# A change to a kernel

A Trainium2 kernel in raw Bass. Each change is traced through the code before it is run; then its result is given, and at the end why.

## The inputs

From the reference program:

~~~python
D_MODEL = 1024
BATCH = 1
SEQ = 1024
DEPTH = 1
DEC_BATCH = 1
DEC_SEQ = 64
PAST_LEN = 512
CHUNK = 64
D_LRU = 512
N_LRU_HEADS = 8
LRU_HEAD_DIM = D_LRU // N_LRU_HEADS
CONV_WIDTH = 4
LRU_C = 8.0
D_S5 = 512
S5_GROUP = 16
N_S5_GROUPS = D_S5 // S5_GROUP
S5_STATE = 64
D_MIX = D_LRU + D_S5
D_IN = 2 * D_LRU + D_S5
PEER_HEADS = 8
PEER_NKEYS = 128
PEER_EXPERTS = PEER_NKEYS * PEER_NKEYS
PEER_DQ = 256
PEER_TOPK = 16
PEER_BLOCK = 256
EPS = 1e-6
kernel_name = "hybrid_rglru_s5_peer_stream_step"
~~~

The reference program's inputs, by name, type and shape:

~~~text
x_prompt: float32 [1, 1024, 1024]
x_sample: float32 [1, 64, 1024]
cache_conv: float32 [1, 1, 3, 512]
state_lru: float32 [1, 1, 512]
state_s5_re: float32 [1, 1, 32, 64]
state_s5_im: float32 [1, 1, 32, 64]
c_prompt: float32 [1, 1024]
c_sample: float32 [1, 1024]
w_ada: float32 [1, 1024, 6144]
b_ada: float32 [1, 6144]
norm1: float32 [1, 1024]
norm2: float32 [1, 1024]
w_in: float32 [1, 1024, 1536]
conv_w: float32 [1, 4, 512]
conv_b: float32 [1, 512]
lru_wa: float32 [1, 8, 64, 64]
lru_ba: float32 [1, 512]
lru_wx: float32 [1, 8, 64, 64]
lru_bx: float32 [1, 512]
lru_lam: float32 [1, 512]
s5_a_re: float32 [1, 32, 64]
s5_a_im: float32 [1, 32, 64]
s5_log_dt: float32 [1, 32]
s5_b_re: float32 [1, 32, 64, 16]
s5_b_im: float32 [1, 32, 64, 16]
s5_c_re: float32 [1, 32, 16, 64]
s5_c_im: float32 [1, 32, 16, 64]
s5_d: float32 [1, 512]
s5_w_glu: float32 [1, 512, 512]
s5_b_glu: float32 [1, 512]
gn_lru: float32 [1, 512]
gn_s5: float32 [1, 512]
w_out: float32 [1, 1024, 1024]
peer_wq: float32 [1, 1024, 2048]
peer_keys: float32 [1, 8, 2, 128, 128]
peer_u: float32 [1, 16384, 1024]
peer_v: float32 [1, 16384, 1024]
norm_f: float32 [1024]
~~~

## The kernel

This version passes the check below. Parts that the changes do not touch are left out, as marked.

~~~python
from contextlib import ExitStack
import concourse.bass as bass
from concourse import mybir
F32 = mybir.dt.float32
F32R = mybir.dt.float32r
U32 = mybir.dt.uint32
ALU = mybir.AluOpType
ACT = mybir.ActivationFunctionType
AX = mybir.AxisListType
P = 128
DM = 1024
DK = DM // P
SEQ, DSEQ = 1024, 64
NT = SEQ + DSEQ
L = 8
NC, NCS = SEQ // L, DSEQ // L
DL = 512
ML = DL // P
DIN = 3 * DL
CW = 4
LRU_C = 8.0
G, GS, SP = 32, 16, 64
PAIRS = G // 2
HEADS, TOPK, NKEYS = 8, 16, 128
NTILE = 9
EPS = 1e-6
SLOTS = NC + 1 + NCS + 1
SFLAT = PAIRS * SLOTS
CHUNKS = [(0, 3, 384), (3, 3, 384), (6, 2, 320)]
NS = 4
NSC = NS * P
ND = NT - NSC
NB = ND // 64
DCHUNKS = [(0, 5, 320), (5, 4, 256)]
NROWS = P * P
STEPS = NS * P // 8
TWO_PI = 6.283185307179586
MAGIC = 12582912.0
NEG = -3.0e38
NLINK = 20
NCAND = 4 * 16 + 12 * 4
PACK = {}
# ... lines 43 to 49 left out
NPACK = _at
ARENA = 49936
PRM = 49936
W1 = NC + 1 + NCS
NMOD = 32
X0, HT, WZ, WU = 0, 9216, 17920, 26112
WADA = (9216, 13312, 30208, 34304)
OC, K0, XR, TMP1152, JUNK0, BADA = 38400, 43008, 43008, 43008, 44160, 47360
BBW, PWW, PWR, DDG, TMP256 = 48112, 48624, 48912, 49168, 49680
EE, XRTMP, UT_, US_, U8_ = 0, 4416, 30464, 34848, 26112
VV, T1, T2, MD = (4416, 6624), 35360, 43008, 45216
XAP, XAS, XC, GA, TT = 26112, 8832, 0, 43760, 26112
RG, IG, TG, HS, YL = 9216, 13568, 17920, 0, 17920
WGLU, MODB = 22272, (35360, 36384, 24320)
GYT, YS5, SQ = 26112, 34848, (9216, 13568)
WOUT, X1, MT, JUNK3 = (4416, 39200), 22272, 31488, 32512
G1B, G2B = 43760, 45808
XN2, H2T = 0, 9216
IALL, PICK, WQ, KEYS, QT, SB, WK = 17920, 21376, 27136, 31232, 33280, 35456, 37760
CAND, CW2, D1, D0 = 38016, 40320, 42624, 44928
TURN = (4608, 5632, 6656, 7680, 23296, 24320, 47232, 48256)
HHI, HLO, RING, UR, UH, YSP, GATE, UVI, HROW = 0, 4608, 9216, 17408, 19456, 21504, 25600, 26112, 27136
PQ, CB, ITR = 9216, 31232, 47616
YB, WR, CBD, VR = 31232, 35840, 40448, 42752
XL, NF, JUNK4, G2L = 0, 17408, 18432, 19456
def trunk(nc, A, O):
    with ExitStack() as ctx:
        def sb(name, shape, dt=F32):
            return ctx.enter_context(nc.sbuf_tensor(name, shape, dt))
        def sem(name):
            return ctx.enter_context(nc.semaphore(name))
        base = nc.sbuf_base
        base += -base % 32
        arena = sb("arena", [P, ARENA + NPACK])
        def placed(name, off, n):
            return nc.alloc_sbuf_tensor_at(name, [P, n], F32, offset=base + 4 * off)
# ... lines 86 to 93 left out
        def rounded(name, off, n):
            return nc.alloc_sbuf_tensor_at(name, [P, n], F32R, offset=base + 4 * off)
# ... lines 96 to 98 left out
        ident = sb("ident", [P, P])
# ... lines 100 to 111 left out
        ps = [ctx.enter_context(nc.psum_tensor(f"ps{i}", [P, 512], F32)) for i in range(8)]
        coef = nc.dram_tensor("coef_dram", (64, P, NB, 2, 64), F32, kind="Internal").ap()
        u_table = nc.dram_tensor("u_table", (NROWS, DM), F32, kind="Internal").ap()
        k0d = nc.dram_tensor("k0_dram", (GS, 4096), F32, kind="Internal").ap()
        yd = nc.dram_tensor("y_dram", (8, GS, 4, L, W1), F32, kind="Internal").ap()
        g2d = nc.dram_tensor("g2_dram", (P, DM), F32, kind="Internal").ap()
        x1d = nc.dram_tensor("x1_dram", (P, 9216), F32, kind="Internal").ap()
        def ar(off, n, parts=P):
            return arena[0:parts, off:off + n]
        def seg(buf, off, n, parts=P):
            return buf[0:parts, off:off + n]
        def par(name, parts=P):
            return prm[0:parts, PACK[name][0]:PACK[name][1]]
        ddg = ar(DDG, DL, GS)
        tmp256 = ar(TMP256, 256)
        bb = ar(BBW, 512).rearrange("p (r n) -> p r n", r=2)
# ... lines 128 to 141 left out
        def iall(a, n, t0, nt, h):
            v = ar(IALL + 1152 * a + P * t0, P * nt, n).rearrange("p (t j) -> p t j", t=nt)
            return v[:, :, bass.ds(TOPK * h, TOPK)]
        def itc(a, b, n, k):
            return ar(ITR + ND * a, ND)[:, bass.ds(64 * b + n, k)]
# ... lines 147 to 149 left out
        def slot(n):
            return seg(ring_buf, 1024 * n, 1024)
        S = {}
        def s(name):
            if name not in S:
                S[name] = sem(name)
            return S[name]
        plan, where = [], {}
        def jobs(stage, n, who):
            for i in range(n):
                where[stage, i] = len(plan)
                plan.append(who(i) if callable(who) else who)
        jobs("biasT", 1, "dve")
        jobs("mod", 1, "dve")
        jobs("k0", 8, "act")
        jobs("h1T", 24, lambda i: "act" if i % 2 else "dve")
        jobs("us", 9, "act")
        jobs("rt", 8, "act")
        jobs("ug", 11, "act")
        jobs("v", 16, "dve")
        jobs("z", 24, "act")
        jobs("gate", 24, "act")
        jobs("y", 12, "act")
        jobs("modB", 1, "dve")
        jobs("g1", 6, "act")
        jobs("glu", 12, "act")
        jobs("rms", 1, "dve")
        jobs("mix", 36, "dve")
        jobs("h2T", 24, lambda i: "act" if i % 2 else "dve")
        n_stage = {}
# ... lines 180 to 182 left out
        bank_full = s("bank_full")
        def empties(upto, e):
            return sum(p == e for p in plan[:upto])
        def bank_for(pe, stage, i):
            j = where[stage, i]
            if j >= 8:
                pe.wait_ge(emptied[plan[j - 8]], empties(j - 7, plan[j - 8]))
            return ps[j % 8]
        def filled(eng, stage, i):
            j = where[stage, i]
            eng.wait_ge(bank_full, j + 1)
            return ps[j % 8]
        def stage_emptied(eng, stage, n=None):
            upto = where[stage, (n or n_stage[stage]) - 1] + 1
            for e in ("act", "dve"):
                if empties(upto, e):
                    eng.wait_ge(emptied[e], empties(upto, e))
        block = ctx.enter_context(nc.Block())
        def group(q, e):
            return 8 * (q // 2) + 2 * e + q % 2
        def y_groups(q):
            return [2 * n + q // 6 for n in range(3 * (q % 6), min(3 * (q % 6) + 3, PAIRS))]
        ut = ar(UT_, G * W1).rearrange("p (g n) -> p g n", g=G)
        def cols(t):
            return (t * P, P) if t < 8 else (SEQ, DSEQ)
        def modulated(eng, who, stage, dst, sc, sh):
            for j in range(8):
                for q in range(3):
                    if plan[where[stage, 3 * j + q]] != who:
                        continue
                    b = filled(eng, stage, 3 * j + q)
                    width, g = (512, 0) if q < 2 else (DSEQ, 1)
                    at = NT * j + 512 * q
                    out = dst[:, at:at + width] if dst is h2_buf else ar(dst + at, width)
                    if who == "act":
                        nc.scalar.activation(out, b[:, 0:width], ACT.Identity, bias=mcol[:, sh + j, g:g + 1],
                                scale=sc[:, j, g:g + 1]).then_inc(emptied["act"], 1)
                    else:
                        nc.vector.tensor_scalar(out, b[:, 0:width], sc[:, j, g:g + 1], mcol[:, sh + j, g:g + 1],
                                                ALU.mult, ALU.add).then_inc(emptied["dve"], 1)
        @block.sync
        def _(sp):
            def load(dst, src, name, n=16):
                sp.dma_start(dst, src).then_inc(s(name), n)
            load(prm[:, :], A["pack"], "params_in")
            load(ar(BADA, P, 48), A["b_ada"][0].rearrange("(j p) -> j p", p=P), "b_ada_in")
            load(ddg, A["ddiag"], "params_in")
            wv = A["w_ada"].rearrange("(k p) n -> p k n", p=P)
            wi = A["w_in"].rearrange("(k p) n -> p k n", p=P)
            for n in range(4):
                load(ar(WADA[n], 4096).rearrange("p (k n) -> p k n", k=8), wv[:, :, 512 * n:512 * n + 512],
                     f"w_ada_in{n}")
                if n == 0:
                    load(ar(X0, 8192).rearrange("p (k d) -> p k d", k=8), A["xp"], "x_in")
                    load(ar(X0 + 8192, 1024, DSEQ), A["xs"], "x_in")
            load(ar(WU, 4096).rearrange("p (k n) -> p k n", k=8), wi[:, :, 1024:1536], "w_us_in")
            load(ar(WZ, 8192).rearrange("p (k n) -> p k n", k=8), wi[:, :, 0:1024], "w_z_in")
            sp.wait_ge(s("k0_ready"), 1)
            sp.dma_start(k0d, ar(K0, 4096, GS)).then_inc(s("k0_out"), 16)
            stage_emptied(sp, "us")
            sp.wait_ge(s("u8_zero"), 1)
            for k in range(L):
                load(ar(U8_, 4096, NCS + 1).rearrange("p (g k i) -> p k g i", g=G, k=L)[1:NCS + 1, k],
                     ar(US_, 512)[8 * k:8 * k + 8, :].rearrange("p (g i) -> p g i", g=G), "u8_in")
            with nc.allow_non_contiguous_dma(reason="last rows of a channel-major buffer"):
                stage_emptied(sp, "z", 12)
                for m in range(ML):
                    sp.dma_start(O["conv_p"][:, m, :], ar(XAP + 1027 * m + 1024, 3)).then_inc(s("states_out"), 16)
                    sp.dma_start(O["conv_s"][:, m, :], ar(XAS + 67 * m + 64, 3)).then_inc(s("states_out"), 16)
            def load_mod(n):
                load(ar(MODB[n % 3], 1024).rearrange("p (k n) -> p k n", k=8),
                     wv[:, :, 2048 + P * n:2048 + P * n + P], f"w_ada_in{n % 3}")
            sp.wait_ge(s("state_ready"), 1)
            load_mod(0)
            load_mod(1)
            sp.wait_ge(s("k0_out"), 16)
            sp.wait_ge(s("t_zeroed"), 1)
            tv = ar(TT, 4096).rearrange("p (g n) -> p g n", g=G)
            kv = k0d.rearrange("p (g n) -> p g n", g=G)
            for j in range(L):
                load(tv[GS * j:GS * j + GS, :, GS * j:P], kv[:, :, 0:P - GS * j], "toeplitz_in")
            sp.wait_ge(bank_full, where["z", 23] + 1)
            load_mod(2)
            load(ar(WGLU, 2048).rearrange("p (k n) -> p k n", k=4), A["w_glu"].rearrange("(k p) n -> p k n", p=P),
                 "w_glu_in")
            for n in range(3, NMOD):
                sp.wait_ge(s("mod_done"), n - 2)
                load_mod(n)
            stage_emptied(sp, "y")
            sp.wait_ge(s("fin_ready"), 2)
            sp.dma_start(O["fin"], fin[:, :]).then_inc(s("states_out"), 16)
            for half in range(2):
                load(ar(WOUT[half], 4096).rearrange("p (k n) -> p k n", k=4),
                     A["w_out"][512 * half:512 * half + 512].rearrange("(k p) n -> p k n", p=P), "w_out_in")
            stage_emptied(sp, "g1")
            sp.dma_start(g2d, ar(G2B, 1024)).then_inc(s("g2_out"), 16)
            sp.wait_ge(s("ys5_ready"), 1)
            load(ar(X1, 8192).rearrange("p (k d) -> p k d", k=8), A["xp"], "x_again_in")
# ... lines 281 to 313 left out
            def store_block(b, buf):
                sp.wait_ge(s("c_moved"), 16 * b + 16)
                sp.dma_start(coef[:, :, bass.ds(b, 1), :, :].rearrange("g p b e n -> p g (b e n)"),
                             ar(CB + 8192 * buf, 8192).rearrange("p (g n) -> p g n", g=64)).then_inc(
                    s(f"coef_out{buf}"), 16)
# ... lines 319 to 329 left out
            def load_u(t, e):
                sp.wait_ge(s("s_bank_full"), 4 * t + 2 * e - 2)
                load(seg(u_in_buf, 1024 * e, 1024), A["ut"][bass.ds(2 * t + e, 1)].rearrange("t p n -> (t p) n"),
                     f"u_in{e}")
            def load_c(t, u):
                load(seg(c_in_buf, 1152 * u, 1152), coef[bass.ds(t, 1)].rearrange("t p b e n -> (t p) (b e n)"),
                     f"c_in{u}")
            def load_v(t, r):
                load(seg(v_in_buf, 2048 * r, 2048), A["vt"][bass.ds(t, 1)].rearrange("t p n -> (t p) n"), f"v_in{r}")
            def load_step(t, r, first=False):
                load_u(t, 0)
                sp.wait_ge(s("w_weighed"), 4 * t - 4)
                load_c(t, r % 2)
                load_u(t, 1)
                if not first:
                    sp.wait_ge(s("v_bank_full"), 8 * t - 8 * (r % 2) - 16)
                load_v(t, r)
# ... lines 347 to 384 left out
                def lk(ins):
                    cnt[0] += 1
                    ins.then_inc(s("decode_chain"), 1)
                    pool.wait_ge(s("decode_chain"), 11 * h + cnt[0])
# ... lines 389 to 422 left out
            def u_rest_of(t, e):
                o = 1024 * e
                pool.wait_ge(s(f"u_hi_ready{e}"), t + 1)
                nc.gpsimd.tensor_tensor(u_lo[:, o:o + 1024], seg(u_in_buf, o, 1024),
                                        u_hi[:, o:o + 1024].bitcast(F32), ALU.subtract).then_inc(
                    s(f"u_lo_ready{e}"), 1)
            def u_rest(t):
                for e in range(2):
                    u_rest_of(t, e)
# ... lines 432 to 434 left out
            def gather(n, table, at):
                nc.gpsimd.indirect_dma_start(
                    out=slot(n), out_offset=None, in_=table,
                    in_offset=bass.IndirectOffsetOnAxis(ap=uvi[:, at:at + 1], axis=0)).then_inc(s(f"ring_in{n}"), 16)
            def u_row(g, p):
                if 8 * g + p >= 4:
                    pool.wait_ge(s("u_rows_done"), 8 * g + p - 3)
                gather(2 * (p % 4), u_table, 16 * g + p)
            def v_row(g, p):
                if 8 * g + p >= 4:
                    pool.wait_ge(s("v_rows_done"), 8 * g + p - 3)
                gather(2 * (p % 4) + 1, v_table, 16 * g + 8 + p)
# ... lines 447 to 457 left out
        def _(pe):
            mm = nc.tensor.matmul
            full = lambda ins: ins.then_inc(bank_full, 1)
            pe.wait_ge(s("csil_ready"), 1)
            cs = csil[:, :].rearrange("p (k s) -> p k s", s=2)
# ... lines 463 to 469 left out
                w = ar(WADA[n], 4096).rearrange("p (k n) -> p k n", k=8)
                for j in range(4):
                    for k in range(8):
                        last = mm(b[:, 8 * n + 2 * j:8 * n + 2 * j + 2], w[:, k, P * j:P * j + P], cs[:, k, :],
                                  start=k == 0, stop=k == 7)
            full(last)
            pe.wait_ge(s("oc_ready1"), 1)
            oc = [ar(OC + 2304 * r, 2304).rearrange("p (a n) -> p a n", a=PAIRS) for r in range(2)]
            for q in range(8):
                b = bank_for(pe, "k0", q)
                for e in range(4):
                    g = group(q, e)
                    lo, pair = 64 * (g % 2), g // 2
                    for r in range(2):
                        last = mm(b[0:GS, P * e:P * e + P],
                                  bb[lo:lo + 64, r, GS * pair:GS * pair + GS], oc[r][lo:lo + 64, pair, 0:P],
                                  start=r == 0, stop=r == 1)
                full(last)
            def turn(stage, nd, src, srcs):
                for j in range(nd):
                    for q in range(3):
                        b = bank_for(pe, stage, 3 * j + q)
                        if q < 2:
                            for t in range(4):
                                last = nc.tensor.transpose(b[:, P * t:P * t + P], src(4 * q + t, j), ident[:, :])
                        else:
                            last = nc.tensor.transpose(b[:, 0:DSEQ], srcs(j), ident[0:DSEQ, 0:DSEQ])
                        full(last)
# ... lines 498 to 509 left out
            pe.wait_ge(s("xr_ready"), 1)
            for q in range(8):
                b = bank_for(pe, "rt", q)
                for n in range(4):
                    last = nc.tensor.transpose(b[:, P * n:P * n + P], ar(XR + 512 * q + P * n, P), ident[:, :])
                full(last)
            stage_emptied(pe, "us")
            pe.wait_ge(s("u8_in"), 16 * L)
            u8 = ar(U8_, 4096, NCS + 1).rearrange("p (g n) -> p g n", g=G)
            for q in range(11):
                b = bank_for(pe, "ug", q)
                for n, g in enumerate(range(3 * q, min(3 * q + 3, G))):
                    nc.tensor.transpose(b[:, W1 * n:W1 * n + P], ut[:, g, 0:P], ident[:, :])
                    last = nc.tensor.transpose(b[:, W1 * n + P:W1 * n + W1], u8[:, g], ident[0:NCS + 1, 0:NCS + 1])
# ... lines 524 to 527 left out
            for a in range(PAIRS):
# ... lines 529 to 533 left out
                full(last)
            pe.wait_ge(s("w_z_in"), 16)
            w = ar(WZ, 8192).rearrange("p (k n) -> p k n", k=8)
            for m in range(8):
# ... lines 538 to 559 left out
                    out = b[:, W1 * n:W1 * n + W1]
                    mm(out, tt[:, g, :], ut[:, g, :], start=True, stop=False)
                    for r in range(2):
                        last = mm(out, oc[r][lo:lo + 64, pair, GS:GS + P], st[r][lo:lo + 64, pair, 0:W1],
                                  start=False, stop=r == 1)
                full(last)
            b = bank_for(pe, "modB", 0)
            for n in range(NMOD):
                pe.wait_ge(s(f"w_ada_in{n % 3}"), 16 * (n // 3 + 2))
                w = ar(MODB[n % 3], 1024).rearrange("p (k n) -> p k n", k=8)
                for k in range(8):
                    last = mm(b[:, 2 * n:2 * n + 2], w[:, k, :], cs[:, k, :], start=k == 0, stop=k == 7)
                if n < NMOD - 1:
                    last.then_inc(s("mod_done"), 1)
            full(last)
            stage_emptied(pe, "modB")
            for q in range(6):
                b = bank_for(pe, "g1", q)
                for n in range(4):
                    j = (16 if q < 4 else 40) + 4 * (q % 2) + n
                    g = q // 2 % 2
                    last = mm(b[:, P * n:P * n + P], mcol[:, j, g:g + 1].to_broadcast([P, P]), ident[:, :],
# ... lines 582 to 619 left out
            def query(hd, hb, i, c, chunks, first=False):
                w = seg(wq_buf, 2048 * hb + 1024 * c, 1024).rearrange("p (k n) -> p k n", k=8)
                if c == 0 and 0 in chunks:
                    pe.wait_ge(s(f"wq_in{hb}"), 16 * i + 16)
                for q in chunks:
                    k0, nk, width = CHUNKS[q]
                    if not (first and c == 0):
                        pe.wait_ge(s("q_moved"), 3 * (2 * hd + c) + q - 2)
                    for k in range(8):
                        last = mm(ps[q][:, 0:width], w[:, k, :], h2[:, k, P * k0:P * k0 + width],
                                  start=k == 0, stop=k == 7)
                    last.then_inc(s("q_full"), 1)
            def key_scores(hd, c, first=False):
                if c == 0:
                    pe.wait_ge(s("kbuf_ready"), hd + 1)
                pe.wait_ge(s("q_moved"), 3 * (2 * hd + c) + 3)
                if not (first and c == 0):
                    pe.wait_ge(s("s_moved"), 2 * hd + c)
                for t in range(NTILE):
                    c0, n = cols(t)
                    last = mm(ps[3 + t // 4][0:n, P * (t % 4):P * (t % 4) + P], ar(QT + NT * c + c0, n),
                              kbuf[:, c, :], start=True, stop=True)
                last.then_inc(s("s_full"), 1)
            def turn_tiles(hd, rs, first=False):
                for r in rs:
                    pe.wait_ge(s(f"ut_in{r % 8}"), 32 * hd + 16 * (r // 8) + 16)
                    for half in range(2):
                        if not (first and r == 0):
                            pe.wait_ge(s("ut_moved"), 32 * hd + 2 * r + half - 1)
                        for k in range(4):
                            last = nc.tensor.transpose(ps[6 + half][:, P * k:P * k + P],
                                                       seg(turn_buf[r % 8], 512 * half + P * k, P), ident[:, :])
                        last.then_inc(s("ut_full"), 1)
# ... lines 653 to 694 left out
            def coef_block(b, first):
                for g in range(8):
                    pe.wait_ge(s("rows_ready"), 8 * b + g + 1)
                    if g % 2:
                        pe.wait_ge(s("i1_rows_ready"), 4 * b + g // 2 + 1)
                    if not (first and g < 4):
                        pe.wait_ge(s("c_moved"), 16 * b + 2 * g - 6)
                    for j in range(8):
                        bank = ps[2 * (g % 4) + j // 4][:, :].rearrange("p (i n) -> p n i", n=4)
                        last = mm(bank[:, j % 4, :], ar(PQ + 2048 * (g % 4) + P * j, P),
                                  ar(PQ + 2048 * (g % 4) + 1024 + P * j, P), start=True, stop=True)
                    last.then_inc(s("c_full"), 1)
# ... lines 707 to 728 left out
            def values(g, wp, m, first=False):
                d, (c0, nb, width) = m // 2, DCHUNKS[m % 2]
                if not (first and m < 4):
                    pe.wait_ge(s("y_added"), 16 * g + m - 3)
                for n in range(4):
                    r, e = 2 * wp + n // 2, n % 2
                    ow = 2304 * wp + 1152 * (n // 2) + ND * e + 64 * c0
                    last = mm(ps[4 + m % 4][:, 0:width], seg(v_in_buf, 2048 * r + 1024 * e + P * d, P),
                              seg(w_in_buf, ow, width), start=n == 0, stop=n == 3)
                last.then_inc(s("v_bank_full"), 1)
            def turn_step(k, r, first=False):
                wp, u = 1 - r // 2, r % 2
                g = 2 * k + (r // 2 - 1)
                for j in range(4):
                    scores(4 * k + r, j)
                    if u == 0 and j == 0:
                        for n in range(2):
                            pe.wait_ge(s(f"v_in{2 * wp + n}"), 16 * k + 16 * (r // 2))
                        pe.wait_ge(s("w_weighed"), 16 * k + 8 * (r // 2))
                    for m in (8 * u + 2 * j, 8 * u + 2 * j + 1):
                        values(g, wp, m, first)
# ... lines 750 to 774 left out
        def _(act):
            av = nc.scalar.activation
            done = lambda ins: ins.then_inc(emptied["act"], 1)
            act.wait_ge(s("params_in"), 32)
            av(csil[:, :], par("cT"), ACT.Sigmoid).then_inc(s("csig_ready"), 1)
# ... lines 780 to 792 left out
            for t in range(NTILE):
                n = cols(t)[1]
                if t:
                    act.wait_ge(s("ssq1"), t)
                av(ar(JUNK0, 1024, n), ar(X0 + 1024 * t, 1024, n), ACT.Square, accum_out=ssq[0:n, t:t + 1]).then_inc(
                    s("ssq1"), 1)
            act.wait_ge(s("mean_squares_ready"), 2)
            av(ssq[:, 18:26], ssq[:, 9:17], ACT.Sqrt).then_inc(s("roots_ready"), 1)
            av(ssq[0:DSEQ, 26:27], ssq[0:DSEQ, 17:18], ACT.Sqrt).then_inc(s("roots_ready"), 1)
            act.wait_ge(s("ssq1"), NTILE)
            for q in range(8):
                b = filled(act, "k0", q)
                k0 = group(q, 0)
                done(nc.scalar.copy(ar(K0, 4096, GS).rearrange("p (g n) -> p g n", g=G)[:, k0:k0 + 7:2, :],
                                    b[0:GS, :].rearrange("p (g n) -> p g n", g=4)))
            act.wait_ge(s("a1_ready"), 1)
            modulated(act, "act", "h1T", HT, a1, 0)
            for t in range(NTILE):
                b = filled(act, "us", t)
                n = cols(t)[1]
                if t < 8:
                    done(nc.scalar.copy(ut[:, :, 0:P].rearrange("p g (k i) -> p k g i", k=L)[:, t],
                                        b[:, :].rearrange("p (g i) -> p g i", g=G)))
                else:
                    done(nc.scalar.copy(ar(US_, 512, n), b[0:n, :]))
            for q in range(8):
                b = filled(act, "rt", q)
                done(nc.scalar.copy(ar(XR + 512 * q, 512), b[:, :]))
            for q in range(11):
                b = filled(act, "ug", q)
                n = W1 * (min(3 * q + 3, G) - 3 * q)
                done(nc.scalar.copy(ar(UT_ + 3 * W1 * q, n), b[:, 0:n]))
            act.wait_ge(s("xa_clear"), 2 * ML)
            for m in range(4):
                for q, (k0, nk, width) in enumerate(CHUNKS):
# ... lines 828 to 852 left out
            act.wait_ge(s("lam_ready"), 1)
            act.wait_ge(emptied["act"], empties(where["gate", 23] + 1, "act"))
            for m in range(ML):
                av(ar(TG + NT * m, NT), ar(RG + NT * m, NT), ACT.Tanh, scale=lrc[:, 20 + m:21 + m]).then_inc(
# ... lines 857 to 863 left out
            for q in range(12):
                b = filled(act, "y", q)
                gs = y_groups(q)
                done(av(ut[:, gs[0]:gs[-1] + 1:2, :], b[:, 0:W1 * len(gs)].rearrange("p (g n) -> p g n", n=W1),
                        ACT.Gelu_apprx_tanh))
            act.wait_ge(emptied["act"], empties(where["y", 11] + 1, "act"))
            for k in range(L):
                act.dma_start(yd.rearrange("m i j k n -> i j m k n")[:, :, :, k],
                              ut[GS * k:GS * k + GS].rearrange("p (j m) n -> p j m n", m=8)).then_inc(s("y_stored"), 16)
            act.wait_ge(s("y_stored"), 16 * L)
            gy = ar(GYT, 4352).rearrange("p (j n) -> p j n", j=4)
            yv = yd.rearrange("m i j k n -> (m i) j k n")
            with nc.allow_non_contiguous_dma(reason="eight columns of each group"):
                for j in range(4):
                    act.dma_start(gy[:, j, 0:SEQ].rearrange("p (k c) -> p k c", k=L), yv[:, j, :, 0:P]).then_inc(
                        s("gy_in"), 16)
                    act.dma_start(gy[:, j, SEQ:NT].rearrange("p (k c) -> p k c", k=L), yv[:, j, :, P + 1:W1]).then_inc(
                        s("gy_in"), 16)
            act.wait_ge(s("yl_ready"), 1)
            for q in range(6):
                b = filled(act, "g1", q)
                done(nc.scalar.copy(ar(G1B + 512 * q if q < 4 else G2B + 512 * (q - 4), 512), b[:, :]))
            for m in range(ML):
                for q, (k0, nk, width) in enumerate(CHUNKS):
                    b = filled(act, "glu", 3 * m + q)
                    done(av(ar(YS5 + NT * m + P * k0, width), b[:, 0:width], ACT.Sigmoid, bias=par("bglu")[:, m:m + 1]))
            av(ar(SQ[0], 4352), ar(YL, 4352), ACT.Square).then_inc(s("sq_ready"), 1)
            act.wait_ge(s("ys5_ready"), 1)
            av(ar(SQ[1], 4352), ar(YS5, 4352), ACT.Square).then_inc(s("sq_ready"), 1)
            act.wait_ge(s("mean_squares_ready"), 4)
            av(ssq[:, 0:16], ssq[:, 18:34], ACT.Sqrt).then_inc(s("roots_ready"), 1)
            av(ssq[0:DSEQ, 16:18], ssq[0:DSEQ, 34:36], ACT.Sqrt).then_inc(s("roots_ready"), 1)
            for t in range(NTILE):
# ... lines 897 to 900 left out
                else:
                    act.wait_ge(s("ssq1"), NTILE)
                av(ar(JUNK3, 1024, n), ar(X1 + 1024 * t, 1024, n), ACT.Square, accum_out=rms3[0:n, t:t + 1]).then_inc(
                    s("ssq3"), 1)
# ... lines 905 to 910 left out
            def softmax_exp(h):
                act.wait_ge(s("softmax_in"), h + 1)
                av(smx[:, 0:8, :], smx[:, 0:8, :], ACT.Exp)
                av(smx[0:DSEQ, 8, :], smx[0:DSEQ, 8, :], ACT.Exp).then_inc(s("softmax_exp"), 1)
            def table_moves(h, rs):
                for r in rs:
                    for half in range(2):
                        act.wait_ge(s("ut_full"), 32 * h + 2 * r + half + 1)
                        nc.scalar.copy(seg(turn_buf[r % 8], 512 * half, 512), ps[6 + half][:, :]).then_inc(
                            s("ut_moved"), 1)
            def head_moves(h, first):
                if not first:
                    act.wait_ge(s("s_full"), 2 * h)
                nc.scalar.copy(ar(WK, 256), ar(KEYS, 2048)[:, bass.ds(256 * h, 256)]).then_inc(s("kbuf_ready"), 1)
                def q_moves(c, qs):
                    for q in qs:
                        act.wait_ge(s("q_full"), 3 * (2 * h + c) + q + 1)
                        width = CHUNKS[q][2]
                        nc.scalar.copy(ar(QT + NT * c + 384 * q, width), ps[q][:, 0:width]).then_inc(s("q_moved"), 1)
                def s_moves(c):
                    act.wait_ge(s("s_full"), 2 * h + c + 1)
                    if not first:
                        act.wait_ge(s("scores_read"), 2 * h + c - 1)
                    for half in range(2):
                        nc.scalar.copy(ar(SB + 1152 * c + 512 * half, 512), ps[3 + half][:, :])
                    nc.scalar.copy(ar(SB + 1152 * c + 1024, P, DSEQ), ps[5][0:DSEQ, 0:P]).then_inc(s("s_moved"), 1)
                q_moves(0, (0, 1, 2))
                table_moves(h, range(0, 4))
# ... lines 939 to 954 left out
            for n in range(2 * NS):
                act.wait_ge(s("rows_full"), n + 1)
                nc.scalar.copy(seg(h_rows, 512 * n, 512), ps[n][:, :]).then_inc(s("h_rows_ready"), 1)
            softmax_exp(HEADS - 1)
            for b in range(8):
                act.wait_ge(s(f"table_out{b}"), 16 * 16)
            for a in range(3):
                for q in range(2):
                    act.wait_ge(s("picksT_full"), 2 * a + q + 1)
                    width = (512, DSEQ)[q]
                    nc.scalar.copy(ar(ITR + ND * a + 512 * q, width), ps[2 * a + q][:, 0:width]).then_inc(
                        s("picksT_moved"), 1)
            act.wait_ge(s("picksT_moved"), 6)
            act.wait_ge(s("h_split"), 2)
            def u_first(t, e):
                act.wait_ge(s(f"u_in{e}"), 16 * t + 16)
                nc.scalar.copy(u_hi[:, 1024 * e:1024 * e + 1024], seg(u_in_buf, 1024 * e, 1024)).then_inc(
                    s(f"u_hi_ready{e}"), 1)
            def first_rows(b, g):
                at = PQ + 2048 * (g % 4)
                for j in range(8):
                    last = av(ar(at + P * j, P), iota[:, :], ACT.Square, scale=-1.0, bias=itc(0, b, 8 * g + j, 1))
                last.then_inc(s("i1_squares_ready"), 1)
                act.wait_ge(s("i1_squares_ready"), 4 * b + g // 2 + 1)
                rows = ar(at, 1024)
                av(rows, rows, ACT.Relu, scale=-1.0, bias=ones[:, :]).then_inc(s("i1_rows_ready"), 1)
# ... lines 981 to 1046 left out
        def _(dve):
            V = nc.vector
            chain = [0]
            def link(ins):
                chain[0] += 1
                ins.then_inc(s("dve_chain"), 1)
                dve.wait_ge(s("dve_chain"), chain[0])
            def tt(o, a, b, op):
                return V.tensor_tensor(o, a, b, op)
            def ts(o, a, x, y, op0, op1=None):
                return V.tensor_scalar(o, a, x, y, op0, op1) if op1 is not None else V.tensor_scalar(o, a, x, None, op0)
            done = lambda ins: ins.then_inc(emptied["dve"], 1)
            C = lambda i: s5c[:, i, :]
# ... lines 1060 to 1113 left out
            def b3(v, shape):
                return v.unsqueeze(2).to_broadcast(shape)
            def cmul(o_re, o_im, a_re, a_im, b_re, b_im, t1, neg=False, flag=None):
                tt(o_re, a_re, b_re, ALU.mult)
                link(tt(t1, a_im, b_im, ALU.mult))
                link(tt(o_re, o_re, t1, ALU.subtract))
                tt(o_im, a_im, b_re, ALU.mult)
                link(tt(t1, a_re, b_im, ALU.mult))
                if neg:
                    last = V.scalar_tensor_tensor(out=o_im, in0=o_im, scalar=-1.0, in1=t1, op0=ALU.mult,
                                                  op1=ALU.subtract)
                else:
                    last = tt(o_im, o_im, t1, ALU.add)
                if flag:
                    last.then_inc(s(flag), 1)
                    dve.wait_ge(s(flag), 1)
                else:
                    link(last)
# ... lines 1132 to 1146 left out
            def rnorm(src, mid, root, n8, ns, width, nth):
                ts(mid[:, 0:n8], src[:, 0:n8], 1.0 / width, EPS, ALU.mult, ALU.add).then_inc(s("mean_squares_ready"), 1)
                ts(mid[0:DSEQ, n8:n8 + ns], src[0:DSEQ, n8:n8 + ns], 1.0 / width, EPS, ALU.mult, ALU.add).then_inc(
                    s("mean_squares_ready"), 1)
                dve.wait_ge(s("roots_ready"), 2 * nth)
                link(V.reciprocal(root[:, 0:n8], root[:, 0:n8]))
                link(V.reciprocal(root[0:DSEQ, n8:n8 + ns], root[0:DSEQ, n8:n8 + ns]))
# ... lines 1154 to 1168 left out
            link(tt(dd, dd, ident[0:GS, 0:GS].unsqueeze(1).to_broadcast([GS, G, GS]), ALU.mult))
            dve.wait_ge(s("ssq1"), NTILE)
            rnorm(ssq[:, 0:9], ssq[:, 9:18], ssq[:, 18:27], 8, 1, DM, 1)
            for t in range(NTILE):
                n = cols(t)[1]
                x = ar(X0 + 1024 * t, 1024, n)
                ts(x, x, ssq[0:n, 18 + t:19 + t], None, ALU.mult).then_inc(s("xn_ready"), 1)
            def mod_columns(stage, j0, nj):
                b = filled(dve, stage, 0)
                m = mcol[:, j0:j0 + nj, :]
                dve.wait_ge(emptied["dve"], empties(where[stage, 0], "dve"))
                done(tt(m, b[:, 0:2 * nj].rearrange("p (j s) -> p j s", s=2), m, ALU.add))
                dve.wait_ge(emptied["dve"], empties(where[stage, 0] + 1, "dve"))
            def one_plus(dst, sc0, norm, name):
                link(ts(dst[:, :, :], mcol[:, sc0:sc0 + 8, :], 1.0, None, ALU.add))
                tt(dst[:, :, :], dst[:, :, :], par(norm).unsqueeze(2).to_broadcast([P, 8, 2]), ALU.mult).then_inc(
                    s(name), 1)
            mod_columns("mod", 0, 16)
            one_plus(a1, 8, "norm1", "a1_ready")
            dve.wait_ge(s("a1_ready"), 1)
            modulated(dve, "dve", "h1T", HT, a1, 0)
            stage_emptied(dve, "k0")
            kb = ar(K0, 4096, GS).rearrange("p (g n) -> p g n", g=G)[:, :, 0:GS]
            tt(kb, kb, dd, ALU.add).then_inc(s("k0_ready"), 1)
            stage_emptied(dve, "h1T")
            E = [ar(EE + SFLAT * r, SFLAT).rearrange("p (a n) -> p a n", a=PAIRS) for r in range(2)]
            for r, v, c in ((0, 1.0, 14), (1, 0.0, 12)):
                link(V.memset(E[r][:, :, 0:1], v))
                link(V.tensor_copy(E[r][:, :, 1], C(c)))
            dve.wait_ge(s("k0_out"), 16)
            cmul(f4(XR, 8), f4(XR + 2048, 8), dup(bb[:, 0, :], 8), dup(bb[:, 1, :], 8), pb(pwr[:, 0], 8),
                 pb(pwr[:, 1], 8), f4(XRTMP, 8), flag="xr_ready")
            for m in (1, 2, 4, 8, 16, 32, 64):
                shp = [P, PAIRS, m]
                cmul(E[0][:, :, m + 1:2 * m + 1], E[1][:, :, m + 1:2 * m + 1], E[0][:, :, 1:m + 1],
                     E[1][:, :, 1:m + 1], E[0][:, :, m:m + 1].to_broadcast(shp), E[1][:, :, m:m + 1].to_broadcast(shp),
                     ar(XRTMP, PAIRS * m).rearrange("p (a m) -> p a m", m=m))
            for r in range(2):
                link(V.tensor_copy(E[r][:, :, NC + 1:SLOTS], E[r][:, :, 0:NCS + 1]))
            vs = [ar(VV[r], SFLAT).rearrange("p (a n) -> p a n", a=PAIRS) for r in range(2)]
            for a in range(PAIRS):
                b = filled(dve, "v", a)
                for r in range(2):
                    last = V.tensor_copy(vs[r][:, a, 1:SLOTS], b[:, W1 * r:W1 * r + W1])
                done(last)
            for m in range(ML):
# ... lines 1215 to 1277 left out
                tk = lambda off, n: ar(off, n).rearrange("p (c k) -> p k c", k=L)
                ct = lambda off, n: ar(off, n).rearrange("p (k c) -> p k c", k=L)
                tt(ct(YL + o, SEQ), tk(HS + o, SEQ), tk(GA + o, SEQ), ALU.mult)
                last = tt(ct(YL + o + SEQ, DSEQ), tk(HS + o + SEQ, DSEQ), tk(GA + o + SEQ, DSEQ), ALU.mult)
            last.then_inc(s("yl_ready"), 1)
            dve.wait_ge(s("yl_ready"), 1)
            mod_columns("modB", 16, NMOD)
            one_plus(a2, 32, "norm2", "a2_ready")
            dve.wait_ge(s("gy_in"), 16 * 8)
            stage_emptied(dve, "glu")
            tt(ar(YS5, 4352), ar(YS5, 4352), ar(GYT, 4352), ALU.mult).then_inc(s("ys5_ready"), 1)
            dve.wait_ge(s("sq_ready"), 2)
            for src, name in ((YL, "gnl"), (YS5, "gns")):
# ... lines 1291 to 1302 left out
            for t in range(NTILE):
                n, g = cols(t)[1], t // 8
                for nh in range(2):
# ... lines 1306 to 1309 left out
                    done(ts(m0, b[0:n, :], rl, None, ALU.mult))
                    dve.wait_ge(emptied["dve"], empties(where["mix", 4 * t + 2 * nh] + 1, "dve"))
                    b = filled(dve, "mix", 4 * t + 2 * nh + 1)
                    done(V.scalar_tensor_tensor(out=m0, in0=b[0:n, :], scalar=rs, in1=m0, op0=ALU.mult, op1=ALU.add))
                    dve.wait_ge(emptied["dve"], empties(where["mix", 4 * t + 2 * nh + 1] + 1, "dve"))
                    link(tt(m0, m0, ar(G1B + 1024 * g + 512 * nh, 512, n), ALU.mult))
                    last = tt(m1, m1, m0, ALU.add)
# ... lines 1317 to 1331 left out
                def lk(ins):
                    cnt[0] += 1
                    ins.then_inc(s("pick_chain"), 1)
                    dve.wait_ge(s("pick_chain"), NLINK * h + cnt[0])
# ... lines 1336 to 1480 left out
            def dot(g, u, p):
                dve.wait_ge(s(f"ring_in{2 * (p % 4)}"), 32 * g + 16 * (p // 4) + 16)
                row = slot(2 * (p % 4))
                V.scalar_tensor_tensor(out=row, in0=row, scalar=1.0, in1=h_rows[:, bass.ds(1024 * tile_of[0], 1024)],
                                       op0=ALU.mult, op1=ALU.mult, accum_out=dots[:, u, p:p + 1]).then_inc(
                    s("u_rows_done"), 1)
            def weights_of(g, u):
                dve.wait_ge(s("acts_ready"), g + 1)
                tt(acts[:, u, :], acts[:, u, :], gates[:, bass.ds(8 * g, 8)], ALU.mult).then_inc(s("pick_weights"), 1)
                dve.wait_ge(s("pick_weights"), g + 1)
            def add_row(g, u, p, first=False):
                dve.wait_ge(s(f"ring_in{2 * (p % 4) + 1}"), 32 * g + 16 * (p // 4) + 16)
                if not (first and p == 0):
                    dve.wait_ge(s("v_rows_done"), 8 * g + p)
                y = y_rows[:, bass.ds(1024 * tile_of[1], 1024)]
                V.scalar_tensor_tensor(out=y, in0=slot(2 * (p % 4) + 1), scalar=acts[:, u, p:p + 1], in1=y,
                                       op0=ALU.mult, op1=ALU.add).then_inc(s("v_rows_done"), 1)
            def add_up(t, m, first=False):
                c0, nb, width = DCHUNKS[m % 2]
                dve.wait_ge(s("v_bank_full"), 16 * t + m + 1)
                if not first:
                    dve.wait_ge(s("y_added"), 16 * t + m - 15)
                y = seg(y_sum_buf, ND * (m // 2) + 64 * c0, width)
                tt(y, ps[4 + m % 4][:, 0:width], y, ALU.add).then_inc(s("y_added"), 1)
            def u_rest(t, e):
                o = 1024 * e
                dve.wait_ge(s(f"u_hi_ready{e}"), t + 1)
                tt(u_lo[:, o:o + 1024], seg(u_in_buf, o, 1024), u_hi[:, o:o + 1024].bitcast(F32),
                   ALU.subtract).then_inc(s(f"u_lo_ready{e}"), 1)
# ... lines 1510 to 1578 left out
_ROWS = {"pack": (P, NPACK), "b_ada": (2, 6 * DM), "ddiag": (GS, DL), "w_ada": (DM, 6 * DM), "xp": (P, L, DM),
         "xs": (DSEQ, DM), "w_in": (DM, DIN), "w_glu": (DL, DL), "w_out": (DM, DM), "keys": (P, 2048),
         "wq": (HEADS, P, 2048), "ut": (P, P, DM), "vt": (64, P, 2048), "norm_f": (P, DM)}
_OUTS = {"yp": (P, L, DM), "ys": (DSEQ, DM), "conv_p": (P, ML, 3), "conv_s": (P, ML, 3), "fin": (P, 72)}
def kernel(**inputs):
# ... lines 1584 to 1587 left out
    def chan(a):
        return a.reshape(a.shape[0], -1, P).transpose(2, 1, 0)
    def pairs(a):
        a = a.reshape((PAIRS, 2, SP) + a.shape[2:])
        return np.moveaxis(a, 0, 2).reshape((P, PAIRS) + a.shape[3:])
    def heads(a):
        out = np.zeros((P, ML, P), a.dtype)
        for h in range(8):
            o = 64 * (h % 2)
            out[o:o + 64, h // 2, o:o + 64] = a[h]
        return out
# ... lines 1599 to 1626 left out
    for name, shape in _ROWS.items():
        arrays[f"in_{name}"] = np.ascontiguousarray(data[name])
        assert arrays[f"in_{name}"].shape == shape, (name, arrays[f"in_{name}"].shape)
        A[name] = nc.dram_tensor(f"in_{name}", shape, F32, kind="ExternalInput").ap()
    for name, shape in _OUTS.items():
        O[name] = nc.dram_tensor(f"out_{name}", shape, F32, kind="ExternalOutput").ap()
# ... lines 1633 to 1638 left out
    def s5(o):
        return f[:, o:o + 16].reshape(2, SP, PAIRS).transpose(2, 0, 1).reshape(1, 1, G, SP)
# ... lines 1641 to 1644 left out
~~~

## The check

Each version is built for the chip and then run in the instruction-level simulator with its race detector on. The run must end, and the outputs must be finite and agree with the reference within bounds. A version can fail by a data race, a semaphore race, a deadlock, NaN or inf, wrong values, a read of memory that it has not written, or a refusal by the build. The simulator fills memory that was never written with NaN and refuses most reads of bytes that still belong to an earlier tile. The race detector takes semaphore waits and drains, with what follows from them, as order. Queue order serves between TensorE's matmuls and transposes, except in the row-tile case below; on another engine it does not order a compute instruction's write after an earlier compute instruction's read, whatever the distance. It also counts as data races, when nothing orders them, two engines on one PSUM bank and 32-partition quadrant, reads included; two matmuls from different row tiles of one tiling mode into one bank and quadrant; and two Pool instructions in which different Q7 cores both read or both write the same 16 partitions, the cores being counted from each operand's start partition. A wait on an engine's compute instruction covers its earlier compute instructions. Most reads of SBUF or PSUM bytes last written under another tensor's name are refused, padding included.

## Change 1, to the kernel above

~~~diff
--- before.py
+++ after.py
@@ -54,14 +54,14 @@
 NMOD = 32
 X0, HT, WZ, WU = 0, 9216, 17920, 26112
 WADA = (9216, 13312, 30208, 34304)
-OC, K0, XR, TMP1152, JUNK0, BADA = 38400, 43008, 43008, 43008, 44160, 47360
+OC, K0, XR, TMP1152, JUNK0, BADA = 38400, 17920, 43008, 43008, 44160, 47360
 BBW, PWW, PWR, DDG, TMP256 = 48112, 48624, 48912, 49168, 49680
 EE, XRTMP, UT_, US_, U8_ = 0, 4416, 30464, 34848, 26112
 VV, T1, T2, MD = (4416, 6624), 35360, 43008, 45216
 XAP, XAS, XC, GA, TT = 26112, 8832, 0, 43760, 26112
 RG, IG, TG, HS, YL = 9216, 13568, 17920, 0, 17920
 WGLU, MODB = 22272, (35360, 36384, 24320)
-GYT, YS5, SQ = 26112, 34848, (9216, 13568)
+MROW, GYT, YS5, SQ = 38400, 26112, 34848, (9216, 13568)
 WOUT, X1, MT, JUNK3 = (4416, 39200), 22272, 31488, 32512
 G1B, G2B = 43760, 45808
 XN2, H2T = 0, 9216
@@ -161,16 +161,17 @@
                 plan.append(who(i) if callable(who) else who)
         jobs("biasT", 1, "dve")
         jobs("mod", 1, "dve")
-        jobs("k0", 8, "act")
         jobs("h1T", 24, lambda i: "act" if i % 2 else "dve")
         jobs("us", 9, "act")
         jobs("rt", 8, "act")
+        jobs("k0", 8, "act")
         jobs("ug", 11, "act")
         jobs("v", 16, "dve")
         jobs("z", 24, "act")
         jobs("gate", 24, "act")
         jobs("y", 12, "act")
-        jobs("modB", 1, "dve")
+        jobs("modB", 8, "act")
+        jobs("modT", 1, "dve")
         jobs("g1", 6, "act")
         jobs("glu", 12, "act")
         jobs("rms", 1, "dve")
@@ -232,18 +233,21 @@
             for n in range(4):
                 load(ar(WADA[n], 4096).rearrange("p (k n) -> p k n", k=8), wv[:, :, 512 * n:512 * n + 512],
                      f"w_ada_in{n}")
-                if n == 0:
+                if n == 1:
+                    sp.wait_ge(s("w_ada_in0"), 16)
+                if n == 3:
+                    sp.wait_ge(s("w_ada_in1"), 16)
                     load(ar(X0, 8192).rearrange("p (k d) -> p k d", k=8), A["xp"], "x_in")
                     load(ar(X0 + 8192, 1024, DSEQ), A["xs"], "x_in")
             load(ar(WU, 4096).rearrange("p (k n) -> p k n", k=8), wi[:, :, 1024:1536], "w_us_in")
-            load(ar(WZ, 8192).rearrange("p (k n) -> p k n", k=8), wi[:, :, 0:1024], "w_z_in")
-            sp.wait_ge(s("k0_ready"), 1)
-            sp.dma_start(k0d, ar(K0, 4096, GS)).then_inc(s("k0_out"), 16)
             stage_emptied(sp, "us")
-            sp.wait_ge(s("u8_zero"), 1)
             for k in range(L):
                 load(ar(U8_, 4096, NCS + 1).rearrange("p (g k i) -> p k g i", g=G, k=L)[1:NCS + 1, k],
                      ar(US_, 512)[8 * k:8 * k + 8, :].rearrange("p (g i) -> p g i", g=G), "u8_in")
+            sp.wait_ge(s("k0_ready"), 1)
+            sp.dma_start(k0d, ar(K0, 4096, GS)).then_inc(s("k0_out"), 16)
+            sp.wait_ge(s("k0_out"), 16)
+            load(ar(WZ, 8192).rearrange("p (k n) -> p k n", k=8), wi[:, :, 0:1024], "w_z_in")
             with nc.allow_non_contiguous_dma(reason="last rows of a channel-major buffer"):
                 stage_emptied(sp, "z", 12)
                 for m in range(ML):
@@ -255,7 +259,6 @@
             sp.wait_ge(s("state_ready"), 1)
             load_mod(0)
             load_mod(1)
-            sp.wait_ge(s("k0_out"), 16)
             sp.wait_ge(s("t_zeroed"), 1)
             tv = ar(TT, 4096).rearrange("p (g n) -> p g n", g=G)
             kv = k0d.rearrange("p (g n) -> p g n", g=G)
@@ -266,7 +269,10 @@
             load(ar(WGLU, 2048).rearrange("p (k n) -> p k n", k=4), A["w_glu"].rearrange("(k p) n -> p k n", p=P),
                  "w_glu_in")
             for n in range(3, NMOD):
-                sp.wait_ge(s("mod_done"), n - 2)
+                if n % 4 == 2:
+                    sp.wait_ge(bank_full, where["modB", n // 4 - 1] + 1)
+                else:
+                    sp.wait_ge(s("mod_done"), n - 2 - (n - 2) // 4)
                 load_mod(n)
             stage_emptied(sp, "y")
             sp.wait_ge(s("fin_ready"), 2)
@@ -473,18 +479,6 @@
                         last = mm(b[:, 8 * n + 2 * j:8 * n + 2 * j + 2], w[:, k, P * j:P * j + P], cs[:, k, :],
                                   start=k == 0, stop=k == 7)
             full(last)
-            pe.wait_ge(s("oc_ready1"), 1)
-            oc = [ar(OC + 2304 * r, 2304).rearrange("p (a n) -> p a n", a=PAIRS) for r in range(2)]
-            for q in range(8):
-                b = bank_for(pe, "k0", q)
-                for e in range(4):
-                    g = group(q, e)
-                    lo, pair = 64 * (g % 2), g // 2
-                    for r in range(2):
-                        last = mm(b[0:GS, P * e:P * e + P],
-                                  bb[lo:lo + 64, r, GS * pair:GS * pair + GS], oc[r][lo:lo + 64, pair, 0:P],
-                                  start=r == 0, stop=r == 1)
-                full(last)
             def turn(stage, nd, src, srcs):
                 for j in range(nd):
                     for q in range(3):
@@ -513,7 +507,20 @@
                 for n in range(4):
                     last = nc.tensor.transpose(b[:, P * n:P * n + P], ar(XR + 512 * q + P * n, P), ident[:, :])
                 full(last)
+            pe.wait_ge(s("oc_ready1"), 1)
+            oc = [ar(OC + 2304 * r, 2304).rearrange("p (a n) -> p a n", a=PAIRS) for r in range(2)]
+            for q in range(8):
+                b = bank_for(pe, "k0", q)
+                for e in range(4):
+                    g = group(q, e)
+                    lo, pair = 64 * (g % 2), g // 2
+                    for r in range(2):
+                        last = mm(b[0:GS, P * e:P * e + P],
+                                  bb[lo:lo + 64, r, GS * pair:GS * pair + GS], oc[r][lo:lo + 64, pair, 0:P],
+                                  start=r == 0, stop=r == 1)
+                full(last)
             stage_emptied(pe, "us")
+            pe.wait_ge(s("u8_zero"), 1)
             pe.wait_ge(s("u8_in"), 16 * L)
             u8 = ar(U8_, 4096, NCS + 1).rearrange("p (g n) -> p g n", g=G)
             for q in range(11):
@@ -563,16 +570,23 @@
                         last = mm(out, oc[r][lo:lo + 64, pair, GS:GS + P], st[r][lo:lo + 64, pair, 0:W1],
                                   start=False, stop=r == 1)
                 full(last)
-            b = bank_for(pe, "modB", 0)
             for n in range(NMOD):
+                if n % 4 == 0:
+                    b = bank_for(pe, "modB", n // 4)
                 pe.wait_ge(s(f"w_ada_in{n % 3}"), 16 * (n // 3 + 2))
                 w = ar(MODB[n % 3], 1024).rearrange("p (k n) -> p k n", k=8)
                 for k in range(8):
-                    last = mm(b[:, 2 * n:2 * n + 2], w[:, k, :], cs[:, k, :], start=k == 0, stop=k == 7)
-                if n < NMOD - 1:
+                    last = mm(b[0:2, P * (n % 4):P * (n % 4) + P], cs[:, k, :], w[:, k, :], start=k == 0, stop=k == 7)
+                if n % 4 < 3:
                     last.then_inc(s("mod_done"), 1)
+                else:
+                    full(last)
+            stage_emptied(pe, "modB")
+            b = bank_for(pe, "modT", 0)
+            for n in range(NMOD):
+                last = mm(b[:, 2 * n:2 * n + 2], ar(MROW + P * n, P, 2), ident[0:2, 0:2], start=True, stop=True)
             full(last)
-            stage_emptied(pe, "modB")
+            stage_emptied(pe, "modT")
             for q in range(6):
                 b = bank_for(pe, "g1", q)
                 for n in range(4):
@@ -799,12 +813,6 @@
             act.wait_ge(s("mean_squares_ready"), 2)
             av(ssq[:, 18:26], ssq[:, 9:17], ACT.Sqrt).then_inc(s("roots_ready"), 1)
             av(ssq[0:DSEQ, 26:27], ssq[0:DSEQ, 17:18], ACT.Sqrt).then_inc(s("roots_ready"), 1)
-            act.wait_ge(s("ssq1"), NTILE)
-            for q in range(8):
-                b = filled(act, "k0", q)
-                k0 = group(q, 0)
-                done(nc.scalar.copy(ar(K0, 4096, GS).rearrange("p (g n) -> p g n", g=G)[:, k0:k0 + 7:2, :],
-                                    b[0:GS, :].rearrange("p (g n) -> p g n", g=4)))
             act.wait_ge(s("a1_ready"), 1)
             modulated(act, "act", "h1T", HT, a1, 0)
             for t in range(NTILE):
@@ -818,6 +826,11 @@
             for q in range(8):
                 b = filled(act, "rt", q)
                 done(nc.scalar.copy(ar(XR + 512 * q, 512), b[:, :]))
+            for q in range(8):
+                b = filled(act, "k0", q)
+                k0 = group(q, 0)
+                done(nc.scalar.copy(ar(K0, 4096, GS).rearrange("p (g n) -> p g n", g=G)[:, k0:k0 + 7:2, :],
+                                    b[0:GS, :].rearrange("p (g n) -> p g n", g=4)))
             for q in range(11):
                 b = filled(act, "ug", q)
                 n = W1 * (min(3 * q + 3, G) - 3 * q)
@@ -879,6 +892,9 @@
                         s("gy_in"), 16)
                     act.dma_start(gy[:, j, SEQ:NT].rearrange("p (k c) -> p k c", k=L), yv[:, j, :, P + 1:W1]).then_inc(
                         s("gy_in"), 16)
+            for q in range(8):
+                b = filled(act, "modB", q)
+                done(nc.scalar.copy(ar(MROW + 512 * q, 512, 2), b[0:2, :]))
             act.wait_ge(s("yl_ready"), 1)
             for q in range(6):
                 b = filled(act, "g1", q)
@@ -1187,15 +1203,11 @@
             one_plus(a1, 8, "norm1", "a1_ready")
             dve.wait_ge(s("a1_ready"), 1)
             modulated(dve, "dve", "h1T", HT, a1, 0)
-            stage_emptied(dve, "k0")
-            kb = ar(K0, 4096, GS).rearrange("p (g n) -> p g n", g=G)[:, :, 0:GS]
-            tt(kb, kb, dd, ALU.add).then_inc(s("k0_ready"), 1)
             stage_emptied(dve, "h1T")
             E = [ar(EE + SFLAT * r, SFLAT).rearrange("p (a n) -> p a n", a=PAIRS) for r in range(2)]
             for r, v, c in ((0, 1.0, 14), (1, 0.0, 12)):
                 link(V.memset(E[r][:, :, 0:1], v))
                 link(V.tensor_copy(E[r][:, :, 1], C(c)))
-            dve.wait_ge(s("k0_out"), 16)
             cmul(f4(XR, 8), f4(XR + 2048, 8), dup(bb[:, 0, :], 8), dup(bb[:, 1, :], 8), pb(pwr[:, 0], 8),
                  pb(pwr[:, 1], 8), f4(XRTMP, 8), flag="xr_ready")
             for m in (1, 2, 4, 8, 16, 32, 64):
@@ -1205,6 +1217,9 @@
                      ar(XRTMP, PAIRS * m).rearrange("p (a m) -> p a m", m=m))
             for r in range(2):
                 link(V.tensor_copy(E[r][:, :, NC + 1:SLOTS], E[r][:, :, 0:NCS + 1]))
+            stage_emptied(dve, "k0")
+            kb = ar(K0, 4096, GS).rearrange("p (g n) -> p g n", g=G)[:, :, 0:GS]
+            tt(kb, kb, dd, ALU.add).then_inc(s("k0_ready"), 1)
             vs = [ar(VV[r], SFLAT).rearrange("p (a n) -> p a n", a=PAIRS) for r in range(2)]
             for a in range(PAIRS):
                 b = filled(dve, "v", a)
@@ -1281,7 +1296,7 @@
                 last = tt(ct(YL + o + SEQ, DSEQ), tk(HS + o + SEQ, DSEQ), tk(GA + o + SEQ, DSEQ), ALU.mult)
             last.then_inc(s("yl_ready"), 1)
             dve.wait_ge(s("yl_ready"), 1)
-            mod_columns("modB", 16, NMOD)
+            mod_columns("modT", 16, NMOD)
             one_plus(a2, 32, "norm2", "a2_ready")
             dve.wait_ge(s("gy_in"), 16 * 8)
             stage_emptied(dve, "glu")
~~~

### Trace

1. The hunks, in order.
 - Constants: `K0` moves 43008 to 17920; `MROW` = 38400 is new.
 - Plan: `k0` moves after `rt`; `modB` becomes 8 ACT jobs; `modT` is 1 DVE job.
 - SP: waits between the `WADA` loads, x load later; the `u8_zero` wait goes; k0 store, `k0_out` wait and `WZ` load come after the u8 loads.
 - SP: the later `k0_out` wait goes; the modulation loop waits on `mod_done` or `bank_full`.
 - PE: k0 matmuls move after `rt`; a `u8_zero` wait is added; modB writes `b[0:2, ...]`; modT turns `MROW`.
 - ACT: k0 copies move after `rt`, and the `ssq1` wait goes; modB copies into `MROW` are added.
 - DVE: the k0 addition moves after the E powers, the `k0_out` wait goes, and `mod_columns` uses `modT`.

2. Is the new K0 place free? It covers columns 17920 to 22015 on 16 partitions. `HT` ends at 9216 + 8704 = 17920. `WADA[1]` ends at 17408 and `WADA[2]` starts at 30208. Only `WZ` (17920 to 26111) lies there. The old code loaded `WZ` there without any wait, so that range had no earlier user. The new `WZ` load follows `sp.wait_ge(s("k0_out"), 16)`, and the full 16 means that the store has read K0. The store itself waits for `k0_ready`, which DVE raises after `stage_emptied(dve, "k0")`. Closed by those waits.

3. Which waits left with the moved K0? `XR` (43008 to 47103) overlaps `JUNK0` (44160 to 45183). DVE writes XR in `cmul`, and before that it has passed `dve.wait_ge(s("ssq1"), NTILE)`, which covers all nine ACT squares. ACT writes XR only after the `rt` transposes, which follow `xr_ready`. The removed ACT wait on `ssq1` guarded only the old K0. `TMP1152` has its uses in left-out setup lines; DVE's later linked operations are waited for before `cmul`, so any DVE use is covered.

4. Does the plan still match each engine's order? PE goes mod, h1T, us, rt, k0, ug. ACT goes its h1T share, us, rt, k0, ug. DVE goes h1T, k0 wait, v. rt needs `xr_ready`, which DVE gives before its k0 wait, so there is no cycle. SP waits for us, loads u8, then waits for `k0_ready`; nothing ahead of that point needs `WZ`. The z matmuls need `w_z_in` only later.

5. Is the U8 load safe without `u8_zero`? It writes partitions 1 to 8. The zeroing is left out; only partition 0 needs it, and PE now waits for both flags before reading. The zeroing's extent is not printed, so nothing is charged here.

6. Do the staggered `WADA` waits misfire? `w_ada_in0` and `w_ada_in1` reach 16 from one load each; their next increments come from `load_mod`, far later on the same SP queue. Harmless.

7. Do the modulation loop's waits name the right matmul? Load n reuses the buffer of n - 3.
 - n = 3: `mod_done` >= 1 - 0 = 1, matmul 0.
 - n = 6: `n % 4 == 2`, so `bank_full` for modB job 0, which matmul 3 raises.
 - n = 7: 5 - 1 = 4, the increments of 0, 1, 2 and 4.
 - n = 30: job 30 // 4 - 1 = 6, raised by matmul 27.
 - n = 31: 29 - 7 = 22; matmuls 0 to 28 hold 7 with n % 4 == 3, so 22 increments reach matmul 28.
 All agree.

8. Are the new matmuls legal? `cs[:, k, :]` is [128, 2] as stationary operand and `w[:, k, :]` is [128, 128] as moving operand, giving [2, 128] at partition 0. Four groups fill 512 fp32 columns, one bank, each finished before the next starts, so the cleared bits of the bank that the Trainium skill's PSUM page describes cost nothing. modT multiplies [2, 128] by `ident[0:2, 0:2]` and gives [128, 2] in columns 2n. Every MROW byte it reads has been copied, since `stage_emptied(pe, "modB")` covers all 8 copies. No value fault.

9. Who else holds the MROW bytes? MROW is 32 * 128 = 4096 columns, 38400 to 42495, on partitions 0 and 1. `OC` (38400 to 43007) lies there; the y matmuls read it. ACT writes MROW only after `filled(act, "modB", q)`, and that PE instruction comes after all y matmuls; the wait covers them. That side closes.

10. The other neighbour is `WOUT = (4416, 39200)`. The second half is 4096 columns, 39200 to 43295, on all partitions. The overlap with MROW is 39200 to 42495 on partitions 0 and 1: part of the second copy and all of copies 2 to 7, and the modT reads from n = 6 (39168 to 39295) on. What holds the `WOUT[1]` load back? On SP:
 `load_mod(n)` up to 31
 `stage_emptied(sp, "y")`
 `sp.wait_ge(s("fin_ready"), 2)`
 `load(ar(WOUT[half], 4096)..., "w_out_in")`
 The furthest PE point awaited is matmul 28 of modB (step 7). `stage_emptied(sp, "y")` asks `emptied["act"]` only up to the y jobs, which precede the modB copies. The `fin_ready` setter is left out, but it concerns the final-state output, with no visible tie to modT.

11. Could some other order cover it? modB job 7 becomes full only after matmul 31, which needs the very load SP issues just before moving on. The ACT copy of job 7 (41984 to 42495) comes after that, as do the modT matmuls. SP waits for neither: its next wait on PSUM work, `stage_emptied(sp, "g1")`, stands after the WOUT loads. ACT in turn waits on `y_stored` before its modB copies, which can put them still later. The old modB kept its result in PSUM and `mcol`, so `WOUT[1]` had to follow the y matmuls' reads of OC, but nothing of modB. Now a DMA writes bytes that ACT writes and PE reads, with nothing between.

12. Weighing. The K0 move, the wait counts, the bank plan and the shapes hold as printed. The overlap of `WOUT[1]` with `MROW` has no ordering on any schedule, and the race detector should report it before a comparison of values could matter. If the load landed early, modulation values would also be wrong, but that is a later symptom. The forecast is a data race between the w_out DMA and the MROW copies or the modT reads.

Verdict before the run: it fails with a data race (chance of passing: 5 in 100).

### Result

The version failed with a data race.

~~~text
RaceCondition: Single-core race (core 0)
WRITE(arena) without proper synchronization with prior op WRITE(arena) which is Activation instruction #167, but this WRITE is only synchronized with Activation instructions through #149. The current op is SDMA packets on HWDGE queue of SP (qSPDynamicHW) engines 0,1,2,3,4,5,6,7,8,9,10,11,12,13,14,15 (#71 on engine 0).
Prior Instruction I-10685 : ACT TensorCopy wait:S[bank_full]>=140 out=[dt.float32@arena_set+38912:[[52156, 2], [1, 512]]] in=[dt.float32@ps3_set:[[512, 2], [1, 512]]]  update:S[banks_emptied_by_act]++1
Current Instruction I-194 :  SP DMACopy out=[dt.float32@arena_set+39200:[[52156, 128], [1024, 4], [1, 1024]]] in=[dt.float32@in_w_out_set+524288:[[1024, 128], [131072, 4], [1, 1024]]] queue=qSPDynamicHW mode=Copy oob_is_err=True cce_op=AluOpType.bypass single_packet=False ant_dge_precooked=True  update:S[w_out_in]+=16
~~~

## Trying a fix

Steps 10 and 11 found this. ACT #167 is modB job 1: `bank_full` 140, `ps3`, MROW columns 38912 to 39423. The SP load of `WOUT[1]` starts at 39200, ordered only through ACT #149. It must wait for modT, the last reader of all eight copies.

~~~diff
--- before.py
+++ after.py
@@ -279,4 +279,6 @@
             sp.dma_start(O["fin"], fin[:, :]).then_inc(s("states_out"), 16)
             for half in range(2):
+                if half == 1:
+                    sp.wait_ge(bank_full, where["modT", 0] + 1)
                 load(ar(WOUT[half], 4096).rearrange("p (k n) -> p k n", k=4),
                      A["w_out"][512 * half:512 * half + 512].rearrange("(k p) n -> p k n", p=P), "w_out_in")
~~~

`bank_full` reaches 147 only at the last modT matmul, and PE passed `stage_emptied(pe, "modB")` before it, so all eight ACT copies and all MROW reads precede the second load. No cycle shows: modT needs matmul loads that SP has already issued and ACT copies that do not need `w_out_in`. `YS5` also reaches 39199, but its glu writes follow modT through PE. A later fault hidden by this one, or a left-out wait, remains the main risk. Chance of passing: 86 in 100.

The patched version passed the check.

The run confirms that holding back the second w_out load until modT is full removes the race, and no second fault showed; the patched version was not run on a chip. The patch cures the fault and leaves the modB result in `MROW`, as the change wanted. It gives up the overlap of the second load with the end of modB and modT, while `WOUT[0]` still needs no such wait.

## Why change 1 failed

The rule is in the check: two engines' accesses to the same bytes, at least one of them a write, need a semaphore order. Here the load of `WOUT[1]` has to follow the last write and the last read of `MROW`. In the kernel before the change, modB stayed in PSUM until DVE added it into `mcol`, and the y wait covered the `OC` reads.

A chip would be exposed too: the Trainium skill's architecture page calls unsynchronised access to the same memory a real hazard. The copy can overwrite w_out rows on partitions 0 and 1, or the DMA can replace modulation rows before PE reads them (not run).

The trace in hindsight. The forecast was right, and steps 10 and 11 decided it. Step 2 is false in "Only `WZ` (17920 to 26111) lies there": `TG`, `YL` and `IALL`, among others, also lie there, though later in the kernel. Step 12 is false in part, "If the load landed early, modulation values would also be wrong": a load landing before a copy leaves that copy's `MROW` values right and loses w_out data. Modulation goes wrong if the load lands between a copy and its modT read. Step 10's "The other neighbour is" is incomplete: `YS5` (34848 to 39199) also shares 38400 to 39199 with `MROW`. ACT writes it only after PE's glu matmuls, which follow the modT reads, so that side is ordered. Later tenants such as `CW2` (from 40320) start inside it as well. Step 5 left the zeroing's extent open, because its lines are left out; the patched version raises no race there. Step 10's doubt about `fin_ready` is settled by the message: order reached ACT #149 only.

To carry over. When a change moves an intermediate from PSUM into an SBUF arena, list every later write, by DMA or by an engine, whose columns and partitions overlap the new scratch. Check that each is ordered, directly or through other waits, after the last write and the last read of the shared bytes, not just after the previous tenant's.
